# Weight-folding pipeline inside the output projection of the pooling layer: smaller items in four buffers, with loads and engine work reordered

A Trainium2 kernel in raw Bass, reviewed for correctness before it was run.

## The reference

~~~python
import math
import jax, jax.numpy as jnp
from jax import lax
import numpy as np
D_MODEL = 1024
BATCH = 1
SEQ = 2048
DEPTH = 2
DEC_BATCH = 8
DEC_SEQ = 4
PAST_LEN = 1024
PAGE_SIZE = 128
N_A_LAYERS = DEPTH // 2
N_B_LAYERS = DEPTH - N_A_LAYERS
D_A = 2 * D_MODEL
POOL_WINDOWS = (2, 4, 8, 16)
N_POOL_GROUPS = len(POOL_WINDOWS)
G_A = D_A // N_POOL_GROUPS
POOL_BUF = max(POOL_WINDOWS) - 1
N_HEADS = 8
HEAD_DIM = D_MODEL // N_HEADS // 2
KD = 2 * HEAD_DIM
VD = 2 * HEAD_DIM
D_B = N_HEADS * VD
Q_BLOCK = 128
SCALE = HEAD_DIM ** -0.5
EPS = 1e-6
kernel_name = 'yoco_pool_diffattn_decode_step'
def rmsnorm(x, g):
    xf = x.astype(jnp.float32)
    y = xf * lax.rsqrt(jnp.mean(xf * xf, axis=-1, keepdims=True) + EPS)
    return (y * g.astype(jnp.float32)).astype(x.dtype)
def alibi_slopes():
    return jnp.asarray(2.0 ** (-8.0 * np.arange(1, N_HEADS + 1) / N_HEADS), dtype=jnp.float32)
def multiscale_pool(u_ext, pos0):
    b, l, _ = u_ext.shape
    t = l - POOL_BUF
    c = jnp.concatenate([jnp.zeros((b, 1, D_A), jnp.float32), jnp.cumsum(u_ext, axis=1)], axis=1)
    pos = pos0 + jnp.arange(t, dtype=jnp.float32)
    outs = []
    for g, w in enumerate(POOL_WINDOWS):
        sl = slice(g * G_A, (g + 1) * G_A)
        hi = c[:, POOL_BUF + 1:POOL_BUF + 1 + t, sl]
        lo = c[:, POOL_BUF + 1 - w:POOL_BUF + 1 - w + t, sl]
        cnt = jnp.minimum(jnp.float32(w), pos + 1.0)
        outs.append((hi - lo) / cnt[None, :, None])
    pooled = jnp.concatenate(outs, axis=-1)
    return pooled - u_ext[:, POOL_BUF:]
def pool_layer(x, buf, pos0, g_norm, w_in, w_map, scale, w_out):
    b, t, _ = x.shape
    uz = rmsnorm(x, g_norm) @ w_in
    u, z = uz[..., :D_A], uz[..., D_A:]
    u_ext = jnp.concatenate([buf.astype(u.dtype), u], axis=1)
    mix = multiscale_pool(u_ext.astype(jnp.float32), pos0)
    mix = jnp.einsum('btgi,gio->btgo', mix.reshape(b, t, N_POOL_GROUPS, G_A), w_map.astype(jnp.float32))
    mix = (mix.reshape(b, t, D_A) * scale.astype(jnp.float32)).astype(x.dtype)
    y = (mix * jax.nn.silu(z)) @ w_out
    return x + y, u_ext[:, -POOL_BUF:]
def shared_kv(x, g_norm, w_kv):
    b, t, _ = x.shape
    kv = rmsnorm(x, g_norm) @ w_kv
    k = kv[..., :N_HEADS * KD].reshape(b, t, N_HEADS, 2, HEAD_DIM)
    v = kv[..., N_HEADS * KD:].reshape(b, t, N_HEADS, VD)
    return k, v
def diff_attn_prompt(q, k, v, lam):
    b, s = q.shape[:2]
    nblk = s // Q_BLOCK
    slopes = alibi_slopes()
    kf = k.astype(jnp.float32)
    vf = v.astype(jnp.float32)
    kpos = jnp.arange(s, dtype=jnp.float32)
    qb = jnp.moveaxis(q.reshape(b, nblk, Q_BLOCK, N_HEADS, 2, HEAD_DIM), 1, 0)
    starts = jnp.arange(nblk, dtype=jnp.float32) * Q_BLOCK
    def block(args):
        qi, start = args
        sc = jnp.einsum('bqhcd,bkhcd->bhcqk', qi.astype(jnp.float32), kf) * SCALE
        dist = (start + jnp.arange(Q_BLOCK, dtype=jnp.float32))[:, None] - kpos[None, :]
        sc = sc - slopes[:, None, None, None] * dist
        sc = jnp.where(dist >= 0, sc, -jnp.inf)
        p = jax.nn.softmax(sc, axis=-1)
        a = p[:, :, 0] - lam * p[:, :, 1]
        return jnp.einsum('bhqk,bkhv->bqhv', a, vf)
    o = lax.map(block, (qb, starts))
    return jnp.moveaxis(o, 0, 1).reshape(b, s, N_HEADS, VD)
def diff_attn_sample(q, k, v, k_past, v_past, lam):
    p_len = k_past.shape[1]
    t = q.shape[1]
    slopes = alibi_slopes()
    qf = q.astype(jnp.float32)
    s_past = jnp.einsum('bqhcd,bkhcd->bhcqk', qf, k_past.astype(jnp.float32)) * SCALE
    s_new = jnp.einsum('bqhcd,bkhcd->bhcqk', qf, k.astype(jnp.float32)) * SCALE
    tpos = jnp.arange(t, dtype=jnp.float32)
    dist_past = (p_len + tpos)[:, None] - jnp.arange(p_len, dtype=jnp.float32)[None, :]
    dist_new = tpos[:, None] - tpos[None, :]
    s_past = s_past - slopes[:, None, None, None] * dist_past
    s_new = jnp.where(dist_new >= 0, s_new - slopes[:, None, None, None] * dist_new, -jnp.inf)
    p = jax.nn.softmax(jnp.concatenate([s_past, s_new], axis=-1), axis=-1)
    a = p[:, :, 0] - lam * p[:, :, 1]
    return (jnp.einsum('bhqk,bkhv->bqhv', a[..., :p_len], v_past.astype(jnp.float32))
            + jnp.einsum('bhqk,bkhv->bqhv', a[..., p_len:], v.astype(jnp.float32)))
def diff_layer(x, k, v, attend, layer_idx, g_norm, w_in, lq1, lk1, lq2, lk2, subln_g, w_out):
    b, t, _ = x.shape
    lambda_init = 0.8 - 0.6 * math.exp(-0.3 * layer_idx)
    qz = rmsnorm(x, g_norm) @ w_in
    q = qz[..., :D_B].reshape(b, t, N_HEADS, 2, HEAD_DIM)
    z = qz[..., D_B:]
    lam = (jnp.exp(jnp.sum(lq1.astype(jnp.float32) * lk1.astype(jnp.float32)))
           - jnp.exp(jnp.sum(lq2.astype(jnp.float32) * lk2.astype(jnp.float32))) + lambda_init)
    o = attend(q, k, v, lam)
    o = rmsnorm(o, subln_g) * (1.0 - lambda_init)
    y = (o.reshape(b, t, D_B).astype(x.dtype) * jax.nn.silu(z)) @ w_out
    return x + y
def trunk(x, pool_bufs, pos0, attend, norm_a_g, w_in_a, w_map_a, scale_a, w_out_a,
          norm_kv_g, w_kv, norm_b_g, w_in_b, lambda_q1, lambda_k1, lambda_q2, lambda_k2,
          subln_g, w_out_b, norm_f_g):
    new_bufs = []
    k = v = None
    for l in range(DEPTH):
        if l < N_A_LAYERS:
            x, buf = pool_layer(x, pool_bufs[l], pos0, norm_a_g[l], w_in_a[l], w_map_a[l],
                                scale_a[l], w_out_a[l])
            new_bufs.append(buf)
            if l == N_A_LAYERS - 1:
                k, v = shared_kv(x, norm_kv_g, w_kv)
        else:
            j = l - N_A_LAYERS
            x = diff_layer(x, k, v, attend, l, norm_b_g[j], w_in_b[j], lambda_q1[j], lambda_k1[j],
                           lambda_q2[j], lambda_k2[j], subln_g[j], w_out_b[j])
    return rmsnorm(x, norm_f_g), k, v, jnp.stack(new_bufs)
def setup_inputs(seed: int = 0) -> dict:
    key = jax.random.key(seed)
    ks = jax.random.split(key, 32)
    n_pages = PAST_LEN // PAGE_SIZE
    n_used = DEC_BATCH * n_pages
    n_pool = (n_used * 5) // 4
    nrm = jax.random.normal
    f32 = jnp.float32
    page_table = jax.random.permutation(ks[0], n_pool)[:n_used].astype(jnp.int32).reshape(DEC_BATCH, n_pages)
    return {
        'x_prompt': nrm(ks[1], (BATCH, SEQ, D_MODEL), f32),
        'x_sample': nrm(ks[2], (DEC_BATCH, DEC_SEQ, D_MODEL), f32),
        'cache_k': nrm(ks[3], (n_pool, PAGE_SIZE, N_HEADS, KD), f32),
        'cache_v': nrm(ks[4], (n_pool, PAGE_SIZE, N_HEADS, VD), f32),
        'state_pool': nrm(ks[5], (N_A_LAYERS, DEC_BATCH, POOL_BUF, D_A), f32),
        'page_table': page_table,
        'norm_a_g': 1.0 + 0.02 * nrm(ks[6], (N_A_LAYERS, D_MODEL), f32),
        'w_in_a': nrm(ks[7], (N_A_LAYERS, D_MODEL, 2 * D_A), f32) * D_MODEL ** -0.5,
        'w_map_a': nrm(ks[8], (N_A_LAYERS, N_POOL_GROUPS, G_A, G_A), f32) * G_A ** -0.5,
        'scale_a': 1.0 + 0.02 * nrm(ks[9], (N_A_LAYERS, D_A), f32),
        'w_out_a': nrm(ks[10], (N_A_LAYERS, D_A, D_MODEL), f32) * D_A ** -0.5,
        'norm_kv_g': 1.0 + 0.02 * nrm(ks[11], (D_MODEL,), f32),
        'w_kv': nrm(ks[12], (D_MODEL, N_HEADS * (KD + VD)), f32) * D_MODEL ** -0.5,
        'norm_b_g': 1.0 + 0.02 * nrm(ks[13], (N_B_LAYERS, D_MODEL), f32),
        'w_in_b': nrm(ks[14], (N_B_LAYERS, D_MODEL, 2 * D_B), f32) * D_MODEL ** -0.5,
        'lambda_q1': 0.1 * nrm(ks[15], (N_B_LAYERS, HEAD_DIM), f32),
        'lambda_k1': 0.1 * nrm(ks[16], (N_B_LAYERS, HEAD_DIM), f32),
        'lambda_q2': 0.1 * nrm(ks[17], (N_B_LAYERS, HEAD_DIM), f32),
        'lambda_k2': 0.1 * nrm(ks[18], (N_B_LAYERS, HEAD_DIM), f32),
        'subln_g': 1.0 + 0.02 * nrm(ks[19], (N_B_LAYERS, VD), f32),
        'w_out_b': nrm(ks[20], (N_B_LAYERS, D_B, D_MODEL), f32) * D_B ** -0.5,
        'norm_f_g': 1.0 + 0.02 * nrm(ks[21], (D_MODEL,), f32),
    }
def reference(x_prompt, x_sample, cache_k, cache_v, state_pool, page_table,
              norm_a_g, w_in_a, w_map_a, scale_a, w_out_a, norm_kv_g, w_kv,
              norm_b_g, w_in_b, lambda_q1, lambda_k1, lambda_q2, lambda_k2,
              subln_g, w_out_b, norm_f_g):
    b_p, s_p, _ = x_prompt.shape
    zero_bufs = jnp.zeros((N_A_LAYERS, b_p, POOL_BUF, D_A), x_prompt.dtype)
    y_prompt, k_p, v_p, pool_prompt = trunk(
        x_prompt, zero_bufs, 0.0, diff_attn_prompt,
        norm_a_g, w_in_a, w_map_a, scale_a, w_out_a, norm_kv_g, w_kv,
        norm_b_g, w_in_b, lambda_q1, lambda_k1, lambda_q2, lambda_k2, subln_g, w_out_b, norm_f_g)
    db, t_s, _ = x_sample.shape
    n_pages = page_table.shape[1]
    past_len = n_pages * PAGE_SIZE
    k_past = cache_k[page_table].reshape(db, past_len, N_HEADS, 2, HEAD_DIM)
    v_past = cache_v[page_table].reshape(db, past_len, N_HEADS, VD)
    attend_s = lambda q, k, v, lam: diff_attn_sample(q, k, v, k_past, v_past, lam)
    y_sample, k_s, v_s, pool_sample = trunk(
        x_sample, state_pool, float(past_len), attend_s,
        norm_a_g, w_in_a, w_map_a, scale_a, w_out_a, norm_kv_g, w_kv,
        norm_b_g, w_in_b, lambda_q1, lambda_k1, lambda_q2, lambda_k2, subln_g, w_out_b, norm_f_g)
    k_prompt_pages = k_p.reshape(b_p, s_p // PAGE_SIZE, PAGE_SIZE, N_HEADS, KD)
    v_prompt_pages = v_p.reshape(b_p, s_p // PAGE_SIZE, PAGE_SIZE, N_HEADS, VD)
    k_sample_rows = k_s.reshape(db, t_s, N_HEADS, KD)
    v_sample_rows = v_s
    return (y_prompt, y_sample, k_prompt_pages, v_prompt_pages, k_sample_rows, v_sample_rows, pool_prompt, pool_sample)
_drawn_inputs = setup_inputs
def setup_inputs(seed=0):
    import zlib
    import numpy as np
    out = dict(_drawn_inputs(seed))
    spreads = {}
    factors = {'norm_a_g': 2.753,
     'scale_a': 5.222,
     'norm_kv_g': 2.834,
     'norm_b_g': 5.712,
     'lambda_q1': 2.794,
     'lambda_k1': 3.835,
     'lambda_q2': 2.983,
     'lambda_k2': 6.024,
     'subln_g': 8.0,
     'norm_f_g': 2.721}
    for name, (base, spread) in spreads.items():
        noise = np.random.default_rng([zlib.crc32(name.encode()), seed]).standard_normal(out[name].shape)
        drawn = base * np.exp(spread * noise) if base else spread * noise
        out[name] = __import__('jax').numpy.asarray(drawn.astype(out[name].dtype))
    for name, factor in factors.items():
        out[name] = (out[name] * factor).astype(out[name].dtype)
    return out
~~~

## The kernel before

This version passed the check below.

Parts that the change does not touch are left out, as marked.

~~~python
import math
from contextlib import ExitStack
import numpy as np
import concourse.bass as bass
from concourse import mybir
ALU = mybir.AluOpType
ACT = mybir.ActivationFunctionType
F32 = mybir.dt.float32
F32R = mybir.dt.float32r
I32 = mybir.dt.int32
AX_X = mybir.AxisListType.X
ds = bass.ds
P = 128
EPS = 1e-6
class Chain:
    def __init__(self, engine, sem, base, steps=None):
        self.engine, self.sem, self.base, self.n, self.steps = engine, sem, base, 0, steps
    def done(self, instruction):
        self.n += 1
        instruction.then_inc(self.sem, 1)
    def wait(self):
        self.engine.wait_ge(self.sem, self.base + self.n)
# ... lines 23 to 27 left out
class Memory:
    def __init__(self, nc, ctx, part):
        self.nc, self.ctx, self.part, self.sems, self.held = nc, ctx, part, [], ExitStack()
    def sb(self, name, shape, dt=F32):
        return self.ctx.enter_context(self.nc.sbuf_tensor(f"{self.part}_{name}", shape, dt))
    def ps(self, name, shape, dt=F32):
        return self.ctx.enter_context(self.nc.psum_tensor(f"{self.part}_{name}", shape, dt))
    def sem(self, name):
        s = self.held.enter_context(self.nc.semaphore(f"{self.part}_{name}"))
# ... lines 37 to 84 left out
WINDOWS = (2, 4, 8, 16)
DOUBLINGS = (1, 2, 4, 8)
HIST = max(WINDOWS) - 1
FIRST = max(WINDOWS)
WROW = len(DOUBLINGS) + 1 + FIRST
LAYER_B = 1
LAMBDA_INIT = 0.8 - 0.6 * math.exp(-0.3 * LAYER_B)
# ... lines 92 to 198 left out
FREE = 1
def three(pe, out, ah, al, bh, bl, first, last):
    pe.matmul(out, ah, bh, start=first, stop=False)
    pe.matmul(out, ah, bl, start=False, stop=False)
    return pe.matmul(out, al, bh, start=False, stop=last)
UNITS = [("u", 0), ("u", 1), ("u", 2), ("z", 0), ("z", 1), ("u", 3), ("z", 2), ("z", 3)]
NU = len(UNITS)
NORM_FIRST = {0: 0, 1: 8, 2: 12, 3: 16, 4: 20}
MAP_AT = {1: 0, 2: 1, 3: 2, 6: 3}
class PoolLayer:
    def __init__(self, nc, ctx, D, K, even, parts, blocks, block_at):
# ... lines 210 to 212 left out
        NG = D["w_map_a"].shape[1]
        DA = D["w_in_a"].shape[2] // 2
        self.DA, self.NG, self.GA = DA, NG, DA // NG
        self.GC = GC = self.GA // P
        m.sb("to_line", [P, 72])
        self.wst = {k: m.sb("w" + k, [P, KC, self.GA]) for k in "uz"}
        self.wmap = [m.sb(f"map{i}", [P, GC, self.GA]) for i in range(2)]
        self.w_in_sem = {k: m.sem(f"w_{k}_in") for k in "uz"}
        self.raw_in = [m.sem(f"raw_in{i}") for i in range(NG + 1)]
        self.map_in = [m.sem(f"map_in{i}") for i in range(2)]
        TL = max(T for _, T, _ in parts)
# ... lines 224 to 228 left out
        HD = D["lambda_q1"].shape[1]
# ... lines 230 to 235 left out
        R, S = parts[-1][2], D["x_prompt"].shape[1]
# ... lines 237 to 247 left out
    def load_w(self, sp, kind, q):
        g = q % self.NG
        src = self.columns(self.D["w_mix"], g * self.GA) if kind == "u" else self.columns(
            self.D["w_in_a"][0], self.DA + g * self.GA)
        sp.dma_start(self.wst[kind][:, :, :], src).then_inc(self.w_in_sem[kind], 16)
    def raw(self, g):
        return self.wst["uz"[g % 2]]
    def load_raw(self, sp, g, ks=slice(None)):
        first = g == 0 and ks.start == 0
# ... lines 257 to 261 left out
    def run(self, nxt):
        nc, D, K, parts = self.nc, self.D, self.K, self.parts
        m, norm = self.m, self.norm
        KC, DA, NG, GA, GC = self.KC, self.DA, self.NG, self.GA, self.GC
        PN = len(parts)
        R = parts[-1][2]
        T = parts[0][1]
        NB = D["state_pool"].shape[1]
        TS = R // NB
        TL = max(t for _, t, _ in parts)
        EW, STEP = HIST + T, HIST + TS
        SW = GC * NB * STEP
        NW, NA = 3, 3
        QN = PN * NG
        NT = QN * NU
        NBLK = len(self.blocks)
        NI = NG * KC
        FIRST_K = 2
        wst, w_in_sem, raw, raw_in, wmap, map_in = self.wst, self.w_in_sem, self.raw, self.raw_in, self.wmap, self.map_in
        map_hi, map_lo = self.maps
        first_block = [min(b for b, (q, _) in enumerate(self.block_at) if q == p) for p in range(PN)] + [NBLK]
# ... lines 283 to 299 left out
        state_bank = acc[2][:, 1, 0:GC * NB * HIST]
        out_sem = [m.sem(f"gated_out{i}") for i in range(2)]
        w_out = [m.sem(f"w_mix_out{i}") for i in range(GC)]
        zeroed, hi, lo, mm, taken_act, taken_dve, pooled, seq, old_out = (
# ... lines 304 to 313 left out
        LAM_AT = 4
# ... lines 315 to 317 left out
        block = m.block()
        def at(n):
            q, i = divmod(n, NU)
            return q // NG, q % NG, q, i, *UNITS[i]
# ... lines 322 to 337 left out
        def norm_steps(p, g, i):
            for second, base in ((False, 0), (True, 2)):
                b = norm_block(p, g, not second, second)
                if b is not None:
                    yield b, i - base
        def first_norm_steps(i):
            return [(b, i - s) for b, s in NORM_FIRST.items() if 0 <= i - s <= 4]
        @block.sync
        def _(sp):
            def store(q, j):
# ... lines 348 to 351 left out
                sp.dma_start(D["gatedT"][g * GA + j * P:g * GA + (j + 1) * P, t0:t0 + n], gated[j % 2][:, 0:n]
                             ).then_inc(out_sem[j % 2], 16)
            def mixed_stored(g):
                for s in w_out:
# ... lines 356 to 362 left out
            def further_loads(x):
# ... lines 364 to 373 left out
                elif x in range(2 * KC, 2 * KC + len(columns)):
                    tile, vector = columns[x - 2 * KC]
                    sp.dma_start(tile[:, :], vector.rearrange("(k p) -> p k", p=P),
                                 allow_slow_non_contiguous=True).then_inc(columns_in, 16)
            for x in range(NI):
                g, k = divmod(x, KC)
# ... lines 380 to 407 left out
            for q in range(QN):
# ... lines 409 to 416 left out
                if p == PN - 1 and g == 1:
                    sp.wait_ge(mm, (PN - 1) * NG * NU)
                    for s in out_sem:
                        sp.wait_ge(s, 16 * NG * GC // 2)
                    nxt.first_loads(sp)
# ... lines 422 to 430 left out
            sp.wait_ge(columns_in, 16 * len(columns))
            for s in out_sem:
                sp.wait_ge(s, 16 * QN * GC // 2)
        @block.gpsimd
# ... lines 435 to 451 left out
        def _(act):
# ... lines 453 to 492 left out
            def split(n):
                if n >= NT:
                    return
                p, g, q, i, kind, j = at(n)
                act.wait_ge(w_in_sem[kind], 16 * q + 16)
                if n >= NW:
                    act.wait_ge(mm, n - NW + 1)
                elif n == NW - 1:
                    act.wait_ge(multiplied, NI)
                act.activation(wh[n % NW][:, :, :], wst[kind][:, :, j * P:(j + 1) * P], ACT.Copy).then_inc(hi, 1)
            def take(n):
                p, g, q, i, kind, j = at(n)
                k = q * GC + j
                a = acc[n % NA]
                act.wait_ge(mm, n + 1)
                if kind == "z":
                    if k >= 2:
                        act.wait_ge(taken_dve, k - 1)
                    N, NCH, CW = chunks(kind, p)
# ... lines 512 to 553 left out
            for n in range(NT):
                p, g, q, i, kind, j = at(n)
                split(n + 2)
                take(n)
# ... lines 558 to 563 left out
        def _(dve):
# ... lines 565 to 603 left out
            def split(n):
                if n >= NT:
                    return
                kind, j = at(n)[4:]
                dve.wait_ge(hi, n + 1)
                dve.tensor_tensor(wl[n % NW][:, :, :], wst[kind][:, :, j * P:(j + 1) * P],
                                  f32(wh[n % NW][:, :, :]), ALU.subtract).then_inc(lo, 1)
            def pool_unit(n):
                p, g, q, i, kind, j = at(n)
                e = ext[j % 2]
                k = q * GC + j
# ... lines 615 to 633 left out
            def gate(n):
                p, g, q, i, kind, j = at(n)
                k = q * GC + j
                N = parts[p][1]
# ... lines 638 to 640 left out
                if k >= 2:
                    dve.wait_ge(out_sem[j % 2], 16 * (k // 2))
                else:
                    dve.wait_ge(columns_in, 16 * len(columns))
# ... lines 645 to 690 left out
            for n in range(NT):
                p, g, q, i, kind, j = at(n)
                split(n + 2)
                if kind == "u":
# ... lines 695 to 704 left out
        def _(pe):
# ... lines 706 to 774 left out
            for n in range(NT):
                p, g, q, i, kind, j = at(n)
                if g == 0 and i == 0:
                    pe.wait_ge(norm.lo, 2 * first_block[p + 1])
# ... lines 779 to 785 left out
                _, NCH, CW = chunks(kind, p)
# ... lines 787 to 796 left out
class OutLayer:
    def __init__(self, nc, ctx, D, full, rest, rows_x, early):
        self.nc, self.ctx, self.D, self.full, self.rest, self.rows_x = nc, ctx, D, full, rest, rows_x
        w = D["w_out_a"][0]
        self.KC, self.N = w.shape[0] // P, w.shape[1]
        self.LK = 2
        m = self.m = Memory(nc, ctx, "outa")
        n = self.LK * self.N
        self.wst = [early[:, i * n:(i + 1) * n].rearrange("p (k n) -> p k n", k=self.LK) for i in range(2)]
        g0, n = 2 * n, self.KC * P
        self.gst = [early[:, g0 + i * n:g0 + (i + 1) * n].rearrange("p (k n) -> p k n", k=self.KC) for i in range(2)]
# ... lines 808 to 811 left out
    def load_w(self, sp, i):
        wv = self.D["w_out_a"][0].rearrange("(k p) n -> p k n", p=P)
        sp.dma_start(self.wst[i % 2][:, :, :], wv[:, i * self.LK:(i + 1) * self.LK, :]).then_inc(self.w_sem[i % 2], 16)
    def first_loads(self, sp):
        self.load_g(sp, 0, 0, P)
# ... lines 817 to 819 left out
    def run(self, nxt, before, K):
        nc, D, m = self.nc, self.D, self.m
        full, rest, rows_x, KC, N, LK = self.full, self.rest, self.rows_x, self.KC, self.N, self.LK
        wst, gst, w_sem, g_sem, load_g = self.wst, self.gst, self.w_sem, self.g_sem, self.load_g
        CG = 4
        QN = N // CG
# ... lines 826 to 838 left out
        with ExitStack() as below:
            t = Memory(nc, below, "proj")
            t.ps("rest", [P, 512])
            first_banks = nxt.first_banks = [t.ps(f"first_{n}", [P, 4, P]) for n in ("turn", "rows")]
        x_sem, out_sem = ([m.sem(f"{n}{i}") for i in range(2)] for n in ("x_in", "out"))
        nxt.early_rows.append(xs[0])
        first_rows, row_sems = nxt.early_rows, nxt.row_sems
        row_stats, junk = m.sb("row_stats", [P, 16]), nxt.first_x[1][:, :, :].rearrange("p k n -> p (k n)")
        row_squared, row_mean, row_root, row_inverted, row_scaled = (
            m.sem("row_" + n) for n in ("squared", "mean", "root", "inverted", "scaled"))
        first_w_hi, first_w_lo, first_turned, first_x_hi, first_x_lo = (
            m.sem("first_" + n) for n in ("w_hi", "w_lo", "turned", "x_hi", "x_lo"))
        self.swept = m.sem("swept")
        w_hi, w_lo, g_hi, g_lo, mm, added, g_begun, gs_in, xr_in, sample_mm, sample_added, sample_out = (
            m.sem(n) for n in ("whi", "wlo", "ghi", "glo", "mm", "added", "g_begun", "g_sample_in", "x_sample_in",
                               "sample_mm", "sample_added", "sample_out"))
        assert rest * CG == P
        pairs = full // 2
        fold = [t[:, :, :].rearrange("p k n -> p (k n)")[:, 0:2048].rearrange("p (i n) -> p i n", i=8) for t in wst]
        FN = 256
        HK, HN = nxt.KC // 2, nxt.W // 2
        items = [(kd, k, c) for kd in range(len(nxt.kinds)) for k in range(HK) for c in range(HN // FN)]
        gains = [K["gain_kv"], K["gain_b"]]
        fold_in, fold_out = ([m.sem(f"{n}{i}") for i in range(2)] for n in ("fold_in", "fold_out"))
        fold_scaled, folded = m.sem("fold_scaled"), m.sem("folded")
        share = [0] + [-(-len(items) * j // 12) for j in range(13)] + 2 * [len(items)]
        def items_of(b):
            return range(share[b], share[b + 1]) if b < 15 else range(0)
        def on_pool(pool):
            before.clear(pool)
            pool.sem_inc(self.swept, 1)
        def on_sp(sp):
            def load_x(b, s):
                sp.dma_start(xs[s][:, :], D["x_prompt"][0, ds(b * P, P), :]).then_inc(x_sem[s], 16)
            gv = D["gatedT"].rearrange("(k p) t -> p k t", p=P)
            sp.dma_start(gs[:, :, :], gv[:, :, full * P:full * P + rest]).then_inc(gs_in, 16)
            load_x(0, 0)
            load_x(1, 1)
            for j in range(CG):
                sp.dma_start(xr[j * rest:(j + 1) * rest, :], rows_x[:, j * QN:(j + 1) * QN]).then_inc(xr_in, 16)
            for i in range(2, KC // LK):
                sp.wait_ge(w_lo, (i - 1) * LK)
                sp.wait_ge(sample_mm, i - 1)
                self.load_w(sp, i)
                if i in (3, 4):
                    sp.wait_ge(g_lo, i - 2)
                    load_g(sp, i - 1, i - 3, P)
            def load_item(x):
                kd, k, c = items[x]
                _, w, half, _ = nxt.kinds[kd]
                if x >= 2:
                    sp.wait_ge(fold_out[x % 2], 16 * (x // 2))
                for r, at in ((k, slice(0, 8, 7)), (k + HK, slice(3, 7, 3))):
                    rows = w[r * P:(r + 1) * P, half * nxt.W:(half + 1) * nxt.W].rearrange("p (h n) -> p h n", h=2)
                    sp.dma_start(fold[x % 2][:, at, :], rows[:, :, c * FN:(c + 1) * FN]).then_inc(fold_in[x % 2], 16)
            def store_item(x):
                kd, k, c = items[x]
                sp.wait_ge(folded, 4 * x + 4)
                at = k * HN + c * FN
                sp.dma_start(D["w_fold"][kd].rearrange("i p n -> p i n")[:, :, at:at + FN], fold[x % 2][:, 0:7, :]
                             ).then_inc(fold_out[x % 2], 16)
            def fold_items(b):
                for x in items_of(b):
                    store_item(x)
                    if x + 2 < len(items):
                        load_item(x + 2)
            def step(i, s, ahead, x_ahead):
                sp.wait_ge(added, 2 * i + s + 1)
                dst = D["x1"][ds((2 * i + s) * P, P), :]
                sp.dma_start(dst, xs[s][:, :]).then_inc(out_sem[s], 16)
                if ahead:
                    sp.wait_ge(g_lo, 2 * i + s + 3)
                    load_g(sp, 2 * i + s + 4, s, P)
                if x_ahead:
                    sp.wait_ge(out_sem[s], 16 * i + 16)
                    load_x(2 * i + s + 2, s)
            step(0, 0, True, True)
            sp.wait_ge(w_lo, KC)
            sp.wait_ge(sample_mm, KC // LK)
            load_item(0)
            load_item(1)
            step(0, 1, True, True)
            sp.wait_ge(sample_added, 1)
            for j in range(CG):
                sp.dma_start(D["x1"][full * P:full * P + rest, j * QN:(j + 1) * QN], xr[j * rest:(j + 1) * rest, :]
                             ).then_inc(sample_out, 16)
            fold_items(1)
            for b in range(2, full - 2):
                step(b // 2, b % 2, b + 4 < full, True)
                fold_items(b)
                if b == full - 4:
                    sp.dma_start(first_rows[0], D["x1"][0:P, :]).then_inc(row_sems[0], 16)
            sp.wait_ge(g_lo, full - 1)
            for r in (1, 2):
                sp.dma_start(first_rows[r], D["x1"][r * P:(r + 1) * P, :]).then_inc(row_sems[r], 16)
            for s in range(2):
                sp.wait_ge(fold_out[s], 16 * (len(items) // 2))
            nxt.load_raw(sp, 0)
            nxt.load_raw(sp, 1)
            step(pairs - 1, 0, False, False)
            sp.wait_ge(out_sem[0], 16 * pairs)
            sp.dma_start(first_rows[3][:, :], D["x1"][3 * P:4 * P, :]).then_inc(row_sems[3], 16)
            sp.wait_ge(first_w_lo, 1)
            nxt.load_raw(sp, 2)
            step(pairs - 1, 1, False, False)
        self.mm, self.added, self.full = mm, added, full
        self.first_w_lo, self.first_x_lo = first_w_lo, first_x_lo
        def finish(sp):
            for s in range(2):
                sp.wait_ge(out_sem[s], 16 * pairs)
            sp.wait_ge(sample_out, 16 * CG)
        self.finish = finish
        def on_act(act):
            def split(i, s, first=0):
                act.wait_ge(g_sem[s], 16 * i + 16)
                if not (isinstance(i, int) and i == 0):
                    act.wait_ge(mm, 2 * i + s - 1)
                act.activation(gh[s][:, first:, :], gst[s][:, first:, :], ACT.Copy).then_inc(g_hi, 1)
            act.wait_ge(g_sem[0], 16)
            act.activation(gh[0][:, 0:LK, :], gst[0][:, 0:LK, :], ACT.Copy).then_inc(g_begun, 1)
            for k in range(KC):
                i, r = divmod(k, LK)
                if k == LK:
                    split(0, 0, LK)
                    split(0, 1)
                act.wait_ge(w_sem[i % 2], 16 * (i // 2) + 16)
                act.activation(wh[:, k, :], wst[i % 2][:, r, :], ACT.Copy).then_inc(w_hi, 1)
            def fold_items(b):
                for x in items_of(b):
                    kd, k, _ = items[x]
                    gain = gains[nxt.kinds[kd][3]]
                    act.wait_ge(fold_in[x % 2], 32 * (x // 2) + 32)
                    for r, at in ((k, slice(0, 8, 7)), (k + HK, slice(3, 7, 3))):
                        w = fold[x % 2][:, at, :]
                        act.activation(w, w, ACT.Copy, scale=gain[:, r:r + 1]).then_inc(fold_scaled, 1)
            for b in range(2, full):
                split(b // 2, b % 2)
                fold_items(b - 2)
            def row_square(r):
                act.wait_ge(row_sems[r], 16)
                if r:
                    act.wait_ge(row_squared, r)
                act.activation(junk, first_rows[r][:, :], ACT.Square, accum_out=row_stats[:, r:r + 1]).then_inc(row_squared, 1)
            def row_sqrt(r):
                act.wait_ge(row_mean, r + 1)
                act.activation(row_stats[:, 8 + r:9 + r], row_stats[:, 4 + r:5 + r], ACT.Sqrt).then_inc(row_root, 1)
            act.wait_ge(g_lo, full)
            row_square(0)
            row_sqrt(0)
            for r in (1, 2):
                row_square(r)
            for r in (1, 2):
                row_sqrt(r)
            act.wait_ge(nxt.raw_in[0], 16)
            act.wait_ge(mm, full - 1)
            act.activation(first_wh[:, :, :], nxt.raw[0][:, :, :], ACT.Copy).then_inc(first_w_hi, 1)
            row_square(3)
# ... lines 996 to 999 left out
        def on_dve(dve):
            def split(i, s, first=0):
                dve.wait_ge(g_hi, 2 * i + s + 1)
                dve.tensor_tensor(gl[s][:, first:, :], gst[s][:, first:, :], f32(gh[s][:, first:, :]), ALU.subtract
                                  ).then_inc(g_lo, 1)
            def add(i, s):
                dve.wait_ge(mm, 2 * i + s + 1)
                dve.wait_ge(x_sem[s], 16 * i + 16)
                dve.tensor_tensor(xs[s][:, :], acc[s][:, :], xs[s][:, :], ALU.add).then_inc(added, 1)
            dve.wait_ge(g_begun, 1)
            dve.tensor_tensor(gl[0][:, 0:LK, :], gst[0][:, 0:LK, :], f32(gh[0][:, 0:LK, :]), ALU.subtract).then_inc(g_begun, 1)
            for k in range(KC):
                i, r = divmod(k, LK)
                if k == LK:
                    split(0, 0, LK)
                    split(0, 1)
                dve.wait_ge(w_hi, k + 1)
                dve.tensor_tensor(wl[:, k, :], wst[i % 2][:, r, :], f32(wh[:, k, :]), ALU.subtract).then_inc(w_lo, 1)
            def fold_items(b):
                for x in items_of(b):
                    f = fold[x % 2]
                    dve.wait_ge(fold_scaled, 2 * x + 2)
                    for step, (out, a, c) in enumerate(((2, 7, 0), (4, 6, 7), (1, 6, 2), (5, 3, 1))):
                        if step >= 2:
                            dve.wait_ge(folded, 4 * x + (1, 3)[step - 2])
                        dve.tensor_tensor(f[:, out, :], f[:, a, :], f[:, c, :], ALU.subtract).then_inc(folded, 1)
            add(0, 0)
            split(1, 0)
            add(0, 1)
            split(1, 1)
            dve.wait_ge(sample_mm, KC // LK)
            dve.wait_ge(xr_in, 16 * CG)
            dve.tensor_tensor(xr[:, :], sample_acc[:, :], xr[:, :], ALU.add).then_inc(sample_added, 1)
            fold_items(1)
            for b in range(2, full - 2):
                add(b // 2, b % 2)
                split(b // 2 + 1, b % 2)
                fold_items(b)
            def row_average(r):
                dve.wait_ge(row_squared, r + 1)
                dve.tensor_scalar(row_stats[:, 4 + r:5 + r], row_stats[:, r:r + 1], 1.0 / N, EPS, ALU.mult, ALU.add
                                  ).then_inc(row_mean, 1)
            def row_scale(r):
                dve.wait_ge(row_root, r + 1)
                dve.reciprocal(row_stats[:, 12 + r:13 + r], row_stats[:, 8 + r:9 + r]).then_inc(row_inverted, 1)
                dve.wait_ge(row_inverted, r + 1)
                dve.tensor_scalar(first_rows[r][:, :], first_rows[r][:, :], row_stats[:, 12 + r:13 + r], None, ALU.mult
                                  ).then_inc(row_scaled, 1)
            row_average(0)
            row_scale(0)
            for r in (1, 2):
                row_average(r)
            for r in (1, 2):
                row_scale(r)
            add(pairs - 1, 0)
            dve.wait_ge(first_w_hi, 1)
            dve.tensor_tensor(first_wl[:, :, :], nxt.raw[0][:, :, :], f32(first_wh[:, :, :]), ALU.subtract).then_inc(first_w_lo, 1)
            row_average(3)
            row_scale(3)
            for r in range(2):
                part = (slice(None), slice(None), slice(r * P, (r + 1) * P))
                dve.wait_ge(first_x_hi, r + 1)
                dve.tensor_tensor(nxt.first_x[1][part], first_banks[r][:, :, :], f32(nxt.first_x[0][part]), ALU.subtract
                                  ).then_inc(first_x_lo, 1)
            add(pairs - 1, 1)
        def on_pe(pe):
            def product_k(s, k):
# ... lines 1067 to 1084 left out
            def sample_product(i):
                pe.wait_ge(w_sem[i % 2], 16 * (i // 2) + 16)
                for r in range(LK):
                    k = i * LK + r
                    for j in range(CG):
                        last = pe.matmul(sample_acc[j * rest:(j + 1) * rest, :], gs[:, k, :], wst[i % 2][:, r, j * QN:(j + 1) * QN],
                                         start=k == 0, stop=k == KC - 1)
                last.then_inc(sample_mm, 1)
            pe.wait_ge(g_begun, 2)
            for i in range(KC // LK):
# ... lines 1095 to 1105 left out
                sample_product(i)
            with pe.Fori(1, pairs - 1) as i:
                product(i, 0)
                product(i, 1)
            product(pairs - 1, 0)
            product(pairs - 1, 1, (0, 1))
        return on_pool, on_sp, on_act, on_dve, on_pe
class Project:
# ... lines 1114 to 1135 left out
    def load_raw(self, sp, n):
        kd, i = n // 7 % len(self.kinds), (0, 3, 1, 2, 4, 5, 6)[n % 7]
        s = self.raw_slot(n)
        sp.dma_start(self.raw[s][:, :, :].rearrange("p k n -> p (k n)"), self.D["w_fold"][kd, i]).then_inc(self.raw_in[s], 16)
    def run(self, nxt, before):
        nc, D, K, m, blocks, KC, CN = self.nc, self.D, self.K, self.m, self.blocks, self.KC, self.CN
        PN, NK, last = self.PARTS, len(self.kinds), self.last
        KH, TH, CT = KC // 2, 2 * P, CN // P
        R = blocks[-1][1]
        NBLK = len(blocks)
        NW, NR = 3, 4
        names = [kd[0] for kd in self.kinds]
        B11, B21, T2, T1, T3, T4, B22 = range(7)
        staged = m.sb("staged", [P, 6, KH, TH])
# ... lines 1150 to 1179 left out
        UNITS = PN * NK
        TILES = [(11, 0), (11, 1), (22, 0), (22, 1), (21, 0), (21, 1), (12, 0), (12, 1)]
        READY = {11: B21, 22: T3, 21: T4, 12: B22}
# ... lines 1183 to 1246 left out
        def on_sp(sp):
# ... lines 1248 to 1273 left out
            for n in range(last):
# ... lines 1275 to 1295 left out
                for t in range(2):
                    for q, r in READY.items():
                        if r == i and name(j) in "vkz":
                            store_tile(j, q, t)
# ... lines 1300 to 1319 left out
        def half_of(b, h):
            if b == NBLK - 1:
                return xs[:, h * KH:(h + 1) * KH, :]
            at = ((A11, A12), (A21, A22))[b % 4 // 2][h]
            return staged[:, at, :, b % 2 * P:(b % 2 + 1) * P]
        def first_bank(b, h):
            return {(0, 0): turn_bank, (0, 1): acc_c[0], (1, 0): row_bank, (1, 1): acc_c[1], (2, 0): acc_b[0],
# ... lines 1327 to 1336 left out
        def on_act(act):
# ... lines 1338 to 1380 left out
            act.wait_ge(before.swept, 1)
            act.wait_ge(before.mm, before.full)
            act.wait_ge(before.first_x_lo, 2)
            for s in (norm.summed, norm.rooted):
# ... lines 1385 to 1528 left out
        def on_pe(pe):
# ... lines 1530 to 1549 left out
            def sample_product(n):
# ... lines 1551 to 1559 left out
                if to is not None:
                    for k in range(KH):
                        for g in range(CT):
                            x = pe.matmul(row_bank[g * R:(g + 1) * R, to, :], xs[:, h0 + k, :], self.raw[s][:, k, g * P:(g + 1) * P],
                                          start=i == B11 and k == 0, stop=i != T1 and k == KH - 1, skip_group_check=True)
                    x.then_inc(sample_mm, 1)
            bank = {B11: acc_a, T2: acc_b, T1: acc_c, B21: acc_a, T3: acc_b, T4: acc_b, B22: acc_c}
# ... lines 1567 to 1581 left out
            def half_product(n, t):
# ... lines 1583 to 1597 left out
                for k in range(KH):
                    first, end = k == 0 and not begun, k == KH - 1
                    pe.matmul(out, xh[i][:, k, tok], wh[n % NW][:, k, :], start=first, stop=False, skip_group_check=begun)
                    pe.matmul(out, xh[i][:, k, tok], wl[n % NW][:, k, :], start=False, stop=False, skip_group_check=begun)
                    x = pe.matmul(out, xl[i][:, k, tok], wh[n % NW][:, k, :], start=False, stop=end, skip_group_check=begun)
                x.then_inc(mm, 1)
            pe.wait_ge(before.swept, 1)
            pe.sem_inc(norm.turned, 2)
            for n in range(last):
                for t in range(2):
                    half_product(n, t)
                    if n == 0 and t == 0:
                        pe.wait_ge(before.added, before.full)
                        for b, h in ((0, 1), (1, 1), (2, 0), (2, 1), (3, 0), (3, 1)):
                            turn_half(b, h)
# ... lines 1613 to 1621 left out
BIG = -1e30
QUAD = 4
class FirstHead:
# ... lines 1625 to 1640 left out
    def first_loads(self, sp):
        HD = self.HD
# ... lines 1643 to 1654 left out
class FirstPages:
# ... lines 1656 to 1673 left out
    def load(self, sp, name, b, g):
        cache, dst, sem = {"k": (self.D["cache_k"], self.kp, self.k_in), "v": (self.D["cache_v"], self.vp, self.v_in)}[name]
        n = sp.value_load(self.table[0:1, ds(b * self.NPG + g, 1)], min_val=0, max_val=cache.shape[0] - 1)
        ahead = name == "v" and isinstance(b, int) and b == 0 and g >= self.V_FIRST
        sp.dma_start(self.v_ahead[:, g - self.V_FIRST, :] if ahead else dst[:, g, :],
                     cache[ds(n, 1), :, :, :].rearrange("o p h d -> (o p) (h d)")).then_inc(sem[g], 16)
def attention(nc, D, K, S, H, head0, early, slot, nxt, before):
    NB = S // P
    HD = K["HD"]
    VD = P
    SCALE = float(HD) ** -0.5
    CH = 1024
    NP = NB // 2
    NU = H * NP
    NX, NG = 6, 5
    NSC, NAT = 3, 4
    FIRST_KQ = 32
# ... lines 1691 to 1717 left out
    with ExitStack() as ctx:
# ... lines 1719 to 1745 left out
        def _(sp):
            KINDS = (("kT", kk, "hi", "lo"), ("qT", qx, "lo", "hi"), ("qT", qs, "hi", "lo"))
# ... lines 1748 to 1755 left out
            def store(u):
                h = u // NP
                for r in range(2):
                    qb = blocks_of(u)[r]
                    sp.wait_ge(o_done, 2 * u + r + 1)
                    sp.dma_start(D["o_rows"][qb * P:(qb + 1) * P, h * P:(h + 1) * P], ost[u % 2][:, r, :]
                                 ).then_inc(out_sem[u % 2], 16)
            for n in (4, 5):
                load_kq(0, n, slice(0, S), kq_in[0])
# ... lines 1765 to 1886 left out
        def _(act):
# ... lines 1888 to 1896 left out
            def take(u, g):
# ... lines 1898 to 1904 left out
                if idx >= NAT:
                    act.wait_ge(applied, idx + 1 - NAT)
                act.activation(at[idx % NAT][:, 0:n, :], t_ps[idx % 2][:, 0:n, :], ACT.Copy).then_inc(taken, 1)
            def result(u, r):
                if not 0 <= u < NU:
                    return
                act.wait_ge(applied, u * NG + groups_before_end(u, r))
                if r == 0 and u >= 2:
                    act.wait_ge(out_sem[u % 2], 32 * (u // 2))
                act.activation(ost[u % 2][:, r, :], o_ps[r], ACT.Copy, scale=inv[u % NSC][:, 2 * r:2 * r + 1]).then_inc(o_done, 1)
            for u in range(NU + 2):
# ... lines 1916 to 1978 left out
def sample_attention(nc, D, K, S, H, NB, TS, first_pages, last, before):
    HD = K["HD"]
    R = NB * TS
    HR = H * TS
    CG = 4
    QUADRANT = P // CG
    ROWS = P
    PAIR = H // CG
    SLOT = 2 * TS
    assert PAIR * SLOT <= QUADRANT and HR == QUADRANT
    NPG, PG = D["page_table"].shape[1], D["cache_k"].shape[1]
    assert PG == P
    PAST = NPG * PG
    KEYS = PAST + TS
    SCALE = float(HD) ** -0.5
    GP = 4
    NG = NPG // GP
    HH = H // 2
    with ExitStack() as ctx:
# ... lines 1998 to 2031 left out
        LB = NB - 1
# ... lines 2033 to 2036 left out
        def _(sp):
            def load_k(b):
                for g in range(NPG):
                    sp.wait_ge(turned, (b - 1) * 2 * NPG + 2 * g + 2)
                    first_pages.load(sp, "k", b, g)
            def load_v(b, first=False):
                if first:
                    sp.dma_start(vnew[:, :], D["v_sample"][0:TS, :]).then_inc(vn_in, 16)
# ... lines 2045 to 2103 left out
        def _(dve):
            CONSTS = 6 + PAIR + 2
# ... lines 2106 to 2361 left out
class LastLayer:
    def __init__(self, nc, ctx, D, K, full, rest, H, w_hi, squares):
        self.D, self.K, self.full, self.rest, self.H = D, K, full, rest, H
        w = D["w_out_b"][0]
# ... lines 2366 to 2430 left out
    def sync(self, sp, sample_stored):
# ... lines 2432 to 2435 left out
        def store(b, s, n=P):
            sp.wait_ge(self.done, b + 1)
            if n < P:
                for rows, cols in zip(self.rest_rows, self.rest_cols):
                    sp.dma_start(self.D["ys_rows"][:, cols], self.y[s][rows, 0:self.QN]).then_inc(self.out_sem[s], 16)
                return
            sp.dma_start(self.D["y_rows"][ds(b * P, P), :], self.y[s][:, :]).then_inc(self.out_sem[s], 16)
        load_oz(2, 0)
        load_oz(3, 1)
# ... lines 2445 to 2462 left out
        store(full, 0, rest)
        sp.wait_ge(self.out_sem[0], 16 * (pairs + len(self.rest_rows)))
        sp.wait_ge(self.out_sem[1], 16 * pairs)
    def gate(self, pool, b, s, n=P):
        pool.wait_ge(self.oz_sem[s], 16 * (b - s) + 32)
# ... lines 2468 to 2500 left out
    def rest_dve(self, dve, b, s):
# ... lines 2502 to 2510 left out
        dve.wait_ge(self.gq_in, 16 * len(self.rest_rows))
        dve.wait_ge(self.out_sem[s], 8 * (b - s))
        dve.scalar_tensor_tensor(out=self.y[s][:, cols], in0=x1[:, cols], scalar=self.yq[s][:, 0:1], in1=self.gq[:, :],
                                 op0=ALU.mult, op1=ALU.mult).then_inc(self.done, 1)
# ... lines 2515 to 2544 left out
    def post_dve(self, dve, b, s, n=P):
# ... lines 2546 to 2560 left out
        if not (isinstance(b, int) and b < 2):
            dve.wait_ge(self.out_sem[s], 8 * (b - s))
        if isinstance(b, int) and b == 1:
            self.same_rows(dve)
# ... lines 2565 to 2573 left out
    def rest_product(self, pe, b, s, n):
# ... lines 2575 to 2582 left out
        pe.wait_ge(self.y_sq, b + 1)
        pe.matmul(self.t_ps[1][:, 0, 0:1], self.same_row[:, :], self.ys[s][:, :], start=True, stop=True).then_inc(self.row_summed, 1)
    def product(self, pe, b, s, n=P):
        pe.wait_ge(self.g_lo, b + 1)
# ... lines 2587 to 2599 left out
def program(nc, D):
    S, DM = D["x_prompt"].shape[1:]
    NB, TS = D["x_sample"].shape[:2]
    R = NB * TS
    NT = S + R
    DA = D["w_in_a"].shape[2] // 2
    half = S // 2
    KC = DM // P
    D["gatedT"] = nc.dram_tensor("gatedT", (DA, NT), F32, kind="Internal").ap()
    D["w_mix"] = nc.dram_tensor("w_mix", (DM, DA), F32, kind="Internal").ap()
    D["w_fold"] = nc.dram_tensor("w_fold", (4, 7, P, KC // 2 * 512), F32, kind="Internal").ap()
    for n in ("x1", "q_rows", "z_rows", "o_rows"):
        D[n] = nc.dram_tensor(n, (NT, DM), F32, kind="Internal").ap()
    for n in ("kT_hi", "kT_lo", "qT_hi", "qT_lo"):
        D[n] = nc.dram_tensor(n, (DM, S), F32, kind="Internal").ap()
# ... lines 2615 to 2620 left out
    with ExitStack() as ctx:
        m = Memory(nc, ctx, "all")
        K = {"ident": m.sb("ident", [P, P]), "neglam": m.sb("neg_lambda", [P, 1]), "gain_v": m.sb("gain_v", [P, 1]),
             "gain_kv": m.sb("gain_kv", [P, KC]), "gain_b": m.sb("gain_b", [P, KC])}
        PARTS = 4
# ... lines 2626 to 2630 left out
        H = D["cache_k"].shape[2]
# ... lines 2632 to 2679 left out
_INS = ["x_prompt", "x_sample", "cache_k", "cache_v", "state_pool", "page_table", "norm_a_g", "w_in_a", "w_map_a",
        "scale_a", "w_out_a", "norm_kv_g", "w_kv", "norm_b_g", "w_in_b", "lambda_q1", "lambda_k1", "lambda_q2",
        "lambda_k2", "subln_g", "w_out_b", "norm_f_g"]
def kernel(**inputs):
# ... lines 2684 to 2687 left out
    for name in _INS:
        a = np.ascontiguousarray(inputs[name])
        arrays[f"in_{name}"] = a
        D[name] = nc.dram_tensor(f"in_{name}", a.shape, mybir.dt.from_np(a.dtype), kind="ExternalInput").ap()
    (B, S, DM), (DB, TS, _) = inputs["x_prompt"].shape, inputs["x_sample"].shape
    _, page, H, KD = inputs["cache_k"].shape
    VD = inputs["cache_v"].shape[3]
# ... lines 2695 to 2701 left out
    for name, shape in outs.items():
        D[name] = nc.dram_tensor(f"out_{name}", shape, F32, kind="ExternalOutput").ap()
# ... lines 2704 to 2707 left out
~~~

## The change

The folding of the next projection's weights runs in the gaps of the output projection, using the two weight staging tiles once their own weights are split. This version halves the item width to 128 columns and keeps four items in flight, two per staging tile, each with its own load and store semaphore. ScalarE and VectorE take up to four items of a block before that block's split or add, and the remaining items afterwards. The reload of the residual rows is moved behind the fold stores so that it does not hold up the sync queue.

~~~diff
--- before.py
+++ after.py
@@ -853,14 +853,15 @@
             m.sem(n) for n in ("whi", "wlo", "ghi", "glo", "mm", "added", "g_begun", "g_sample_in", "x_sample_in",
                                "sample_mm", "sample_added", "sample_out"))
         assert rest * CG == P
         pairs = full // 2
-        fold = [t[:, :, :].rearrange("p k n -> p (k n)")[:, 0:2048].rearrange("p (i n) -> p i n", i=8) for t in wst]
-        FN = 256
+        FN, NF = 128, 4
+        fold = [t[:, :, :].rearrange("p k n -> p (k n)")[:, h * 8 * FN:(h + 1) * 8 * FN].rearrange("p (i n) -> p i n", i=8)
+                for t in wst for h in range(2)]
         HK, HN = nxt.KC // 2, nxt.W // 2
         items = [(kd, k, c) for kd in range(len(nxt.kinds)) for k in range(HK) for c in range(HN // FN)]
         gains = [K["gain_kv"], K["gain_b"]]
-        fold_in, fold_out = ([m.sem(f"{n}{i}") for i in range(2)] for n in ("fold_in", "fold_out"))
+        fold_in, fold_out = ([m.sem(f"{n}{i}") for i in range(NF)] for n in ("fold_in", "fold_out"))
         fold_scaled, folded = m.sem("fold_scaled"), m.sem("folded")
         share = [0] + [-(-len(items) * j // 12) for j in range(13)] + 2 * [len(items)]
         def items_of(b):
             return range(share[b], share[b + 1]) if b < 15 else range(0)
@@ -885,63 +886,66 @@
                     load_g(sp, i - 1, i - 3, P)
             def load_item(x):
                 kd, k, c = items[x]
                 _, w, half, _ = nxt.kinds[kd]
-                if x >= 2:
-                    sp.wait_ge(fold_out[x % 2], 16 * (x // 2))
+                if x >= NF:
+                    sp.wait_ge(fold_out[x % NF], 16 * (x // NF))
                 for r, at in ((k, slice(0, 8, 7)), (k + HK, slice(3, 7, 3))):
                     rows = w[r * P:(r + 1) * P, half * nxt.W:(half + 1) * nxt.W].rearrange("p (h n) -> p h n", h=2)
-                    sp.dma_start(fold[x % 2][:, at, :], rows[:, :, c * FN:(c + 1) * FN]).then_inc(fold_in[x % 2], 16)
+                    sp.dma_start(fold[x % NF][:, at, :], rows[:, :, c * FN:(c + 1) * FN]).then_inc(fold_in[x % NF], 16)
             def store_item(x):
                 kd, k, c = items[x]
                 sp.wait_ge(folded, 4 * x + 4)
                 at = k * HN + c * FN
-                sp.dma_start(D["w_fold"][kd].rearrange("i p n -> p i n")[:, :, at:at + FN], fold[x % 2][:, 0:7, :]
-                             ).then_inc(fold_out[x % 2], 16)
+                sp.dma_start(D["w_fold"][kd].rearrange("i p n -> p i n")[:, :, at:at + FN], fold[x % NF][:, 0:7, :]
+                             ).then_inc(fold_out[x % NF], 16)
             def fold_items(b):
                 for x in items_of(b):
                     store_item(x)
-                    if x + 2 < len(items):
-                        load_item(x + 2)
-            def step(i, s, ahead, x_ahead):
+                    if x + NF < len(items):
+                        load_item(x + NF)
+            def step(i, s, ahead):
                 sp.wait_ge(added, 2 * i + s + 1)
                 dst = D["x1"][ds((2 * i + s) * P, P), :]
                 sp.dma_start(dst, xs[s][:, :]).then_inc(out_sem[s], 16)
                 if ahead:
                     sp.wait_ge(g_lo, 2 * i + s + 3)
                     load_g(sp, 2 * i + s + 4, s, P)
-                if x_ahead:
-                    sp.wait_ge(out_sem[s], 16 * i + 16)
-                    load_x(2 * i + s + 2, s)
-            step(0, 0, True, True)
+            def next_x(b):
+                sp.wait_ge(out_sem[b % 2], 16 * (b // 2) + 16)
+                load_x(b + 2, b % 2)
+            step(0, 0, True)
             sp.wait_ge(w_lo, KC)
             sp.wait_ge(sample_mm, KC // LK)
-            load_item(0)
-            load_item(1)
-            step(0, 1, True, True)
+            for x in range(NF):
+                load_item(x)
+            next_x(0)
+            step(0, 1, True)
             sp.wait_ge(sample_added, 1)
             for j in range(CG):
                 sp.dma_start(D["x1"][full * P:full * P + rest, j * QN:(j + 1) * QN], xr[j * rest:(j + 1) * rest, :]
                              ).then_inc(sample_out, 16)
             fold_items(1)
+            next_x(1)
             for b in range(2, full - 2):
-                step(b // 2, b % 2, b + 4 < full, True)
+                step(b // 2, b % 2, b + 4 < full)
                 fold_items(b)
+                next_x(b)
                 if b == full - 4:
                     sp.dma_start(first_rows[0], D["x1"][0:P, :]).then_inc(row_sems[0], 16)
             sp.wait_ge(g_lo, full - 1)
             for r in (1, 2):
                 sp.dma_start(first_rows[r], D["x1"][r * P:(r + 1) * P, :]).then_inc(row_sems[r], 16)
-            for s in range(2):
-                sp.wait_ge(fold_out[s], 16 * (len(items) // 2))
+            for out in fold_out:
+                sp.wait_ge(out, 16 * (len(items) // NF))
             nxt.load_raw(sp, 0)
             nxt.load_raw(sp, 1)
-            step(pairs - 1, 0, False, False)
+            step(pairs - 1, 0, False)
             sp.wait_ge(out_sem[0], 16 * pairs)
             sp.dma_start(first_rows[3][:, :], D["x1"][3 * P:4 * P, :]).then_inc(row_sems[3], 16)
             sp.wait_ge(first_w_lo, 1)
             nxt.load_raw(sp, 2)
-            step(pairs - 1, 1, False, False)
+            step(pairs - 1, 1, False)
         self.mm, self.added, self.full = mm, added, full
         self.first_w_lo, self.first_x_lo = first_w_lo, first_x_lo
         def finish(sp):
             for s in range(2):
@@ -962,19 +966,20 @@
                     split(0, 0, LK)
                     split(0, 1)
                 act.wait_ge(w_sem[i % 2], 16 * (i // 2) + 16)
                 act.activation(wh[:, k, :], wst[i % 2][:, r, :], ACT.Copy).then_inc(w_hi, 1)
-            def fold_items(b):
-                for x in items_of(b):
+            def fold_items(some):
+                for x in some:
                     kd, k, _ = items[x]
                     gain = gains[nxt.kinds[kd][3]]
-                    act.wait_ge(fold_in[x % 2], 32 * (x // 2) + 32)
+                    act.wait_ge(fold_in[x % NF], 32 * (x // NF) + 32)
                     for r, at in ((k, slice(0, 8, 7)), (k + HK, slice(3, 7, 3))):
-                        w = fold[x % 2][:, at, :]
+                        w = fold[x % NF][:, at, :]
                         act.activation(w, w, ACT.Copy, scale=gain[:, r:r + 1]).then_inc(fold_scaled, 1)
             for b in range(2, full):
+                fold_items(items_of(b - 2)[:NF])
                 split(b // 2, b % 2)
-                fold_items(b - 2)
+                fold_items(items_of(b - 2)[NF:])
             def row_square(r):
                 act.wait_ge(row_sems[r], 16)
                 if r:
                     act.wait_ge(row_squared, r)
@@ -1014,11 +1019,11 @@
                     split(0, 0, LK)
                     split(0, 1)
                 dve.wait_ge(w_hi, k + 1)
                 dve.tensor_tensor(wl[:, k, :], wst[i % 2][:, r, :], f32(wh[:, k, :]), ALU.subtract).then_inc(w_lo, 1)
-            def fold_items(b):
-                for x in items_of(b):
-                    f = fold[x % 2]
+            def fold_items(some):
+                for x in some:
+                    f = fold[x % NF]
                     dve.wait_ge(fold_scaled, 2 * x + 2)
                     for step, (out, a, c) in enumerate(((2, 7, 0), (4, 6, 7), (1, 6, 2), (5, 3, 1))):
                         if step >= 2:
                             dve.wait_ge(folded, 4 * x + (1, 3)[step - 2])
@@ -1029,13 +1034,14 @@
             split(1, 1)
             dve.wait_ge(sample_mm, KC // LK)
             dve.wait_ge(xr_in, 16 * CG)
             dve.tensor_tensor(xr[:, :], sample_acc[:, :], xr[:, :], ALU.add).then_inc(sample_added, 1)
-            fold_items(1)
+            fold_items(items_of(1))
             for b in range(2, full - 2):
+                fold_items(items_of(b)[:NF])
                 add(b // 2, b % 2)
                 split(b // 2 + 1, b % 2)
-                fold_items(b)
+                fold_items(items_of(b)[NF:])
             def row_average(r):
                 dve.wait_ge(row_squared, r + 1)
                 dve.tensor_scalar(row_stats[:, 4 + r:5 + r], row_stats[:, r:r + 1], 1.0 / N, EPS, ALU.mult, ALU.add
                                   ).then_inc(row_mean, 1)
~~~

## The check

The check is the build for the chip, then a run in the instruction-level simulator with its race detector on. The run must end, and the outputs must be finite and agree with the reference within bounds. The ways it can end:

A. it passes
B. a data race: two accesses to the same memory (SBUF, PSUM or DRAM) that nothing orders, a PSUM bank conflict among them
C. a semaphore race: a wait that different increments can meet, or an increment or clear that is not ordered with a wait and can change what the wait sees
D. deadlock or hang: instructions wait on each other for ever, whether the build finds the cycle, the simulator stops, or the run times out
E. NaN or inf turns up in an output or on the way
F. wrong values: finite, but they differ from the reference by more than the check allows
G. a read of memory that was never written or still holds another tile's data, or an access out of bounds
H. the build refuses the kernel: no space, an operand or instruction that the hardware rules do not allow, or a check of the builder such as low-precision accumulation
I. the chip stops the program with an error

## The review, before the run

**Geometry.** Each `wst` tile holds `LK*N` = 2·1024 = 2048 floats per partition. The slice `[:, h * 8 * FN:(h + 1) * 8 * FN]` gives 0:1024 and 1024:2048, so the four `fold` views are disjoint and fill both tiles. Loads are [128, 2, 128] on both sides. Stores are [128, 7, 128] on both sides, and `at = k * HN + c * FN` with c in 0..3 covers 2048 columns exactly once. Safe.

**Item counts.** There are 4 kinds · 4 · 4 = 64 items. `share` has 16 entries: 0, 0, 6, 11, 16, 22, 27, 32, 38, 43, 48, 54, 59, 64, 64, 64. Blocks 1 to 12 therefore carry 5 or 6 items each, and blocks 0, 13 and 14 carry none. `items_of(b)[:NF]` slices a range, which is legal.

**Semaphores.**
- `fold_in[x % NF]` rises by 32 per item, and ScalarE waits for `32 * (x // NF) + 32`. The next load into a slot follows that slot's completed store, so no other increment can meet the wait.
- `fold_out`: the load of x waits for `16 * (x // NF)`, which is every earlier store from that slot. The final wait is 16·16 = 256 on all four, and each slot has exactly 16 stores.
- `fold_scaled` (2 per item) and `folded` (4 per item) count globally in item order. ScalarE, VectorE and SP all still walk items in ascending order.

**First use of the slots.** `load_item(0..3)` still comes after `sp.wait_ge(w_lo, KC)` and `sp.wait_ge(sample_mm, KC // LK)`. VectorE, ScalarE and PE have finished with both staging tiles by then. Safe.

**Deadlock (least trusted place).** ScalarE now takes items before `split(b)`, so the chain needs numbers.
- Start: ScalarE items 0..3 come before split 3. Their loads need `added` ≥ 1, `g_lo` ≥ 3, `w_lo` 16 and `sample_mm` 8. All of these rest on split 2 or earlier, not on split 3.
- Items 4 and 5: their loads follow SP's `g_lo` ≥ 4 and `sample_added`. Those need split 3, which ScalarE issues before items 4 and 5. VectorE has no add between its items 0..5.
- Steady state: after SP's `fold_items(b-1)`, loads reach `share[b]+3`, which is exactly the first four items of block b. VectorE and ScalarE can finish those without SP entering step b.
- The remaining one or two items are loaded in SP's `fold_items(b)`, after `added` ≥ b+1 and `g_lo` ≥ b+3. VectorE produces both with add b and split b+2 before its remainder. ScalarE also issues split b+2 before its own remainder.
- A prefix of five would have locked; four equals the number of slots.
- End: block 12 has items 59..63. Item 63 is loaded after store 59, and its fold comes after split 14.

**Moved residual loads.** `next_x(b)` waits `16 * (b // 2) + 16` on `out_sem`, then loads block b+2 into the same slot. VectorE needs it only at add b+2, a later iteration than the folds SP waits for. Calls for b = 0..13 load blocks 2..15. Each store on an `out_sem` is waited for before the next one on it.

**Later readers.** `first_rows[0]` is still issued after `store_item(63)`. Its `folded` ≥ 256 implies VectorE is past split 14, the same order as before. Rows 0 to 2 of `x1` have been waited for through `next_x(0)`, `next_x(1)` and `next_x(2)`. `nxt.load_raw(sp, 0)` and `load_raw(sp, 1)` follow all four `fold_out` waits, which orders both the DRAM reads and any reuse of the staging tiles.

**VectorE dependencies.** The waits on `4 * x + 1` and `4 * x + 3` inside an item are unchanged. Add still precedes split, so `gl` reuse stays behind `mm`.

**Python and resources.** Every `step` call drops its fourth argument. SP's `fold_items` keeps its integer argument, and the ScalarE and VectorE versions receive ranges. Four more semaphores are allocated. The total is not visible, but the visible lists leave room.

**Numerics.** Per-element arithmetic is unchanged.

Chances: A 0.92, B 0.02, C 0.01, D 0.02, E 0.005, F 0.005, G 0.005, H 0.01, I 0.005.

Forecast: A

## The result

The version passed the check. It also gave the right result on a Trainium2 chip.

## Which parts matter

Each of these was run through the same check:

- the change without its part at lines 889 to 899 (from `if x >= 2:`) of the kernel before: deadlocked ("DeadlockException: Deadlock detected! / simulate(): machine quiescent with 10 timeline(s) still parked — deadlock: /   core 0 I-11125: parked on SemWait { wait: SyncWait { sync_type: semaphore, id: 195, ant_name: Some("outa_ghi"), wait_mode: sem_ge_imm, wait_value: Some(4), wait_reg: None }, receive_overhead_ns: 7 }")

## Why

**The run that decides.** Lines 889 to 899 were put back to the two-buffer rule while SP kept the new loop `for x in range(NF):` with `load_item(x)`. That version deadlocked.

In SP's program `load_item(2)` comes first and `store_item(0)`, inside `fold_items(1)`, comes later. Under the old rule `load_item(2)` waits for `fold_out[0]` ≥ 16, and no store before `store_item(0)` can raise it. SP therefore waits for its own later instruction.

ScalarE, at trip b = 3, has its prefix of items 0 to 3 before `split(1, 1)`. Item 2 waits for `fold_in[2]` ≥ 32. In that mixture no load ever raises `fold_in[2]`, because the loads use `x % 2`.

The parked wait on `outa_ghi` ≥ 4 fits VectorE's `split(1, 1)`, since `dve.wait_ge(g_hi, 2 * i + s + 1)` gives 4. ScalarE would supply the fourth increment after its prefix. The message shows this last link; the earlier two come from reading.

**Why the full change starts.** With `if x >= NF:`, items 0 to 3 wait on no earlier store. SP loads them after `step(0, 0, True)`, `w_lo` and `sample_mm`. `step(0, 0, True)` needs `added` ≥ 1 and `g_lo` ≥ 3. None of these needs ScalarE's trip b = 3, so the prefix is served and `split(1, 1)` follows.

**Why it keeps going.** When SP has finished `fold_items(b - 1)`, its `load_item(x + NF)` has reached item `share[b] + 3`. Those are the four items of `items_of(b)[:NF]`.

VectorE folds them before `add(b // 2, b % 2)` and before the split of block b+2. SP's step b waits for those two results, through `added` and `g_lo`; for b = 12 and 13 `ahead` is false and it waits for `added` alone. The fifth and sixth items are loaded only after step b, and both engines take them from `[NF:]` after the split.

A prefix of five would close a cycle. VectorE would wait before its add for an item that SP loads only after that add (not run).

**Slot reuse.** Four views of 1024 floats fill the two staging tiles without overlap. A reload waits for `16 * (x // NF)` on its slot's own `fold_out`. That store was issued after `folded` reached `4 * x + 4` for the slot's earlier item. Both loads of an item share `fold_in[x % NF]`, and ScalarE waits for their full sum of 32. No newer load of the slot can be in flight then.

Waiting on 16 rather than 32 would let a tile be read too soon (not run).

**Tail.** The 64 items give 16 stores per slot, so `16 * (len(items) // NF)` on all four semaphores orders the `w_fold` writes before `nxt.load_raw`. The stores of each slot before its last were waited for by that slot's reloads.

**Moved residual loads.** `next_x(b)` waits for the store of block b from that slot, then loads block b+2. VectorE uses it at add b+2. The folds SP waits for in between belong to block b, so no cycle arises.

**What the evidence does not settle.** Only one part was left out in a run. The prefix split on the engines and the move of `next_x` were not undone separately. Nothing shown says whether the change is faster.

## On a chip

This version also gave the right result on a Trainium2 chip, so that question is answered for the run reported, though nothing shown gives its speed or how often it was repeated. The Trainium skill's page "DMA: Bandwidth & Descriptors" says a partial semaphore count does not tell which bytes have landed. The fold code waits for full counts on a semaphore per slot, so its order does not depend on how the DMA engines interleave.

## The review in hindsight

The forecast was right. The step that decided it is the load-ahead count: "loads reach `share[b]+3`, which is exactly the first four items of block b", set against SP's step b needing add b and split b+2. The start was traced just as concretely, with items 0 to 3 resting on "split 2 or earlier, not on split 3".

There is one small gap. The review says the load of x waits for "every earlier store from that slot", but does not say outright that the first four loads must carry no wait on a store, since SP issues all four before its first store. By reading, that is the point at which SP stops in the version with lines 889 to 899 put back: it blocks on itself. The code shows it without a run: `for x in range(NF):` stands before `fold_items(1)` in the same queue. The review's statement about `fold_out` implies it, so the conclusion was not affected.

"A prefix of five would have locked" agrees with the count, but no run shows it.

## What to carry to other kernels

When the number of buffers changes, find every place that encodes it, among them, here, the views, the semaphore lists, the first loads, the load-ahead distance, the reuse threshold, ScalarE's threshold for the loads, the prefix length, the modulus on each engine and the final wait. One queue that issues N loads before its first store must not wait for a store until load N, counting from 0; the run with the old threshold and modulus of two left in the loads and stores deadlocked. When consumer work moves ahead of the step that lets the loader go on, count how many items are already loaded by then, and move no more than that number.
